# A change to a kernel

A Trainium2 kernel in raw Bass. Each change is traced through the code before it is run; then its result is given, and at the end why.

## The inputs

From the reference program:

~~~python
D_MODEL = 1024
BATCH = 1
SEQ = 2048
DEPTH = 2
DEC_BATCH = 1
DEC_SEQ = 32
PAST_LEN = 1024
CHUNK = 64
N_HEADS = 16
HEAD_DIM = 64
N_KV_HEADS = 4
GQA_GROUP = N_HEADS // N_KV_HEADS
ATTN_WIDTH = N_HEADS * HEAD_DIM
KV_WIDTH = N_KV_HEADS * HEAD_DIM
WINDOW = 128
WINDOW_CHUNKS = WINDOW // CHUNK
POOL_WIDTH = D_MODEL
POOL_WINDOWS = (2, 4, 8, 16)
N_POOL_GROUPS = len(POOL_WINDOWS)
POOL_GROUP_WIDTH = POOL_WIDTH // N_POOL_GROUPS
POOL_HIST = max(POOL_WINDOWS) - 1
N_POOL_LAYERS = (DEPTH + 1) // 2
N_ATTN_LAYERS = DEPTH // 2
NORM_EPS = 1e-6
MASK_VALUE = -1e30
kernel_name = "chunk_streaming_pool_swa_hybrid_step"
_drawn_inputs = setup_inputs
def setup_inputs(seed: int = 0) -> dict:
    key = jax.random.key(seed)
    ks = jax.random.split(key, 18)
    nrm = jax.random.normal
    f32 = jnp.float32
    return {
        "x_prompt": nrm(ks[0], (BATCH, SEQ, D_MODEL), f32),
        "x_sample": nrm(ks[1], (DEC_BATCH, DEC_SEQ, D_MODEL), f32),
        "c_prompt": nrm(ks[2], (BATCH, D_MODEL), f32),
        "c_sample": nrm(ks[3], (DEC_BATCH, D_MODEL), f32),
        "cache_pool": nrm(ks[4], (N_POOL_LAYERS, DEC_BATCH, POOL_HIST, POOL_WIDTH), f32),
        "cache_k": nrm(ks[5], (N_ATTN_LAYERS, DEC_BATCH, min(WINDOW, PAST_LEN), N_KV_HEADS, HEAD_DIM), f32),
        "cache_v": nrm(ks[6], (N_ATTN_LAYERS, DEC_BATCH, min(WINDOW, PAST_LEN), N_KV_HEADS, HEAD_DIM), f32),
        "norm_g": 1.0 + 0.1 * nrm(ks[7], (DEPTH, D_MODEL), f32),
        "ada_w": 0.5 * D_MODEL ** -0.5 * nrm(ks[8], (DEPTH, D_MODEL, 3 * D_MODEL), f32),
        "ada_b": 0.02 * nrm(ks[9], (DEPTH, 3 * D_MODEL), f32),
        "pool_w_in": D_MODEL ** -0.5 * nrm(ks[10], (N_POOL_LAYERS, D_MODEL, 2 * POOL_WIDTH), f32),
        "pool_w_grp": POOL_GROUP_WIDTH ** -0.5 * nrm(ks[11], (N_POOL_LAYERS, N_POOL_GROUPS, POOL_GROUP_WIDTH, POOL_GROUP_WIDTH), f32),
        "pool_scale": 1.0 + 0.1 * nrm(ks[12], (N_POOL_LAYERS, POOL_WIDTH), f32),
        "pool_w_out": POOL_WIDTH ** -0.5 * nrm(ks[13], (N_POOL_LAYERS, POOL_WIDTH, D_MODEL), f32),
        "attn_w_in": D_MODEL ** -0.5 * nrm(ks[14], (N_ATTN_LAYERS, D_MODEL, 2 * ATTN_WIDTH + 2 * KV_WIDTH), f32),
        "attn_sinks": nrm(ks[15], (N_ATTN_LAYERS, N_HEADS), f32),
        "attn_w_out": ATTN_WIDTH ** -0.5 * nrm(ks[16], (N_ATTN_LAYERS, ATTN_WIDTH, D_MODEL), f32),
        "final_g": 1.0 + 0.1 * nrm(ks[17], (D_MODEL,), f32),
    }
def setup_inputs(seed=0):
    import zlib
    import numpy as np
    out = dict(_drawn_inputs(seed))
    spreads = {}
    factors = {'cache_pool': 2.731, 'pool_scale': 3.215, 'attn_sinks': 8.0}
    for name, (base, spread) in spreads.items():
        noise = np.random.default_rng([zlib.crc32(name.encode()), seed]).standard_normal(out[name].shape)
        drawn = base * np.exp(spread * noise) if base else spread * noise
        out[name] = __import__('jax').numpy.asarray(drawn.astype(out[name].dtype))
    for name, factor in factors.items():
        out[name] = (out[name] * factor).astype(out[name].dtype)
    return out
~~~

## The kernel

This version passes the check below. Parts that the changes do not touch are left out, as marked.

~~~python
from contextlib import ExitStack
import concourse.bass as bass
from concourse import mybir
F32 = mybir.dt.float32
F32R = mybir.dt.float32r
I32 = mybir.dt.int32
ALU = mybir.AluOpType
ACT = mybir.ActivationFunctionType
AX_X = mybir.AxisListType.X
P = 128
D_MODEL = 1024
KT = D_MODEL // P
SEQ = 2048
PART = 512
PARTS = SEQ // PART
SAMPLE = 32
COLS = PART + SAMPLE
TILES = PART // P
GROUPS = 4
WINDOWS = (2, 4, 8, 16)
HIST = 16
HEADS = 16
HEAD_DIM = 64
WINDOW = 128
EPS = 1e-6
BIG = 1e33
RING = 4
AHEAD = 2
LANDING = 4
CHUNKS = 4
SHIFT = 2
LOWEST = -3e38
U_PROMPT = 2 * HIST
U_SAMPLE = U_PROMPT + PART + 2 * HIST
U_COLS = U_SAMPLE + SAMPLE
S_COLS = HIST + PART + HIST + SAMPLE
K_CACHE = WINDOW + PART
K_NEW = K_CACHE + WINDOW
K_COLS = K_NEW + SAMPLE
R_ADA_B, R_NORM, R_FINAL, R_POOL, R_C, R_ALL = 0, 48, 64, 72, 80, 96
def slope(h):
    return 2.0 ** (-8.0 * (h + 1) / HEADS)
def spans(c0, w):
    out = []
    if c0 < PART:
        out.append((c0, min(w, PART - c0), 0))
    if c0 + w > PART:
        s = max(c0, PART)
        out.append((s, c0 + w - s, 1))
    return out
class Schedule:
    def __init__(self):
        self.tiles, self.units, self.items, self.steps = [], [], [], []
        self.last_unit = {}
        self.mods = [(0, 1), (0, 0), (0, 2), (1, 1), (1, 0), (1, 2)]
        self.first = 2 * KT
        self.ada_next = 0
        self.splits = 0
        self.stage = 0
        for p in range(PARTS):
            self.pool(p)
            self.stage += 1
        for p in range(PARTS):
            self.attention(p)
            self.stage += 1
        names = {}
        for j, t in enumerate(self.tiles):
            names.setdefault(t, []).append(j)
        self.home = [names[t][0] for t in self.tiles]
# ... lines 70 to 78 left out
        for u in self.units:
            for kind in (u["kind"], "proj" if u["kind"] in ("u", "gate", "kv", "q", "agate") else None,
                         "anygate" if u["kind"] in ("gate", "agate") else None):
                if kind:
                    u["nth_" + kind] = seen.get(kind, 0) + 1
                    seen[kind] = seen.get(kind, 0) + 1
    def split_to(self, j):
        while self.splits <= j:
            self.steps.append(("W", self.splits))
            self.splits += 1
    def tile(self, name):
        self.tiles.append(name)
        return len(self.tiles) - 1
    def group(self, p, j, kind, **more):
        made = []
        for b, (c0, w) in enumerate(self.blocks(p)):
            self.units.append(dict(u=len(self.units), s=self.stage, p=p, j=j, kind=kind, b=b, c0=c0, w=w, **more))
            made.append(len(self.units) - 1)
        self.last_unit[j] = made[-1]
        return made
    def project(self, u, k_from=0, k_to=KT, split=None):
        self.steps.append(("U", u, k_from, k_to))
        if k_to == KT and self.units[u]["b"] == 0:
            self.split_to((self.units[u]["j"] if split is None else split) + AHEAD)
    def ada(self, count=1):
        for _ in range(count):
            i = self.ada_next
            self.ada_next += 1
            self.steps.append(("ADA", i))
            if i % KT == KT - 1:
                self.steps.append(("MR", i // KT))
    def blocks(self, p):
        return [(0, COLS // 2), (COLS // 2, COLS // 2)] if p == 0 else [(0, PART)]
    def out_rows(self, p):
        return ([TILES] if p == 0 else []) + list(range(TILES))
    def pool(self, p):
        s = self.steps
        n_tok = TILES + (p == 0)
        if p == 0:
            for t in range(2):
                s.append(("XL", p, t))
# ... lines 120 to 138 left out
        pending = []
        def emit(us):
            for u in us:
                self.project(u)
# ... lines 143 to 154 left out
        for g in range(GROUPS):
            for i in range(2):
                emit(self.group(p, self.tile(("pin", 2 * g + i)), "u", n=2 * g + i, g=g, i=i))
                if g < 2:
                    self.ada(1)
                elif g == 2 and i:
                    self.ada(1)
                if i == 1:
                    s.append(("PL", p, g, 0))
            late = []
            for i in range(2):
                us = self.group(p, self.tile(("pin", KT + 2 * g + i)), "gate", n=KT + 2 * g + i, g=g, i=i)
                for u in us:
                    self.project(u)
                    s.append(("E1", u))
                    if i == 0 and u == us[0]:
                        s.extend([("PQ", p, g, 0), ("PL", p, g, 1)])
                    s.extend(late)
                    late = [("E2", u)]
# ... lines 174 to 177 left out
                        self.ada(1)
                    else:
                        s.append(("MT", 2 + p))
                        if p == 2:
                            s.append(("SH", 1))
            j = self.tile(("grp", g))
            for m in range(2):
                for u in self.group(p, j, "z", n=2 * g + m, g=g, m=m):
                    self.project(u)
                    s.extend(late)
                    late = [("E1", u)]
            s.extend(late)
        if p in (0, PARTS - 1):
            s.append(("PS", p))
        behind = {}
        if p + 1 < PARTS:
            begin = [[("XL", p + 1, 0), ("XL", p + 1, 1)]]
            turn = [[("XS", p + 1, t), ("XT", p + 1, t)] for t in range(TILES)]
            more = [[("XL", p + 1, t)] for t in (2, 3)]
            heads = [("HS", p + 1, k) for k in range(KT)]
            behind = {2: turn[0] + more[0], 3: turn[1] + more[1], 4: turn[2], 5: turn[3] + [("NA", p + 1, 0)] + heads[:4],
                      6: heads[4:] + [("NB", p + 1)]}
        else:
            begin, behind = self.next_attention(0)
        self.out_units("pout", 0, p, begin + [(0, 0, 6), (1, 0, 6), (2, 0, 6)], behind)
    def next_attention(self, p):
        heads = [("HS", PARTS + p, k) for k in range(KT)]
        return [[("XA", p)]], {3: heads[:2], 4: heads[2:4], 5: heads[4:6] + [("DG", p)], 6: heads[6:] + [("NB", PARTS + p)]}
    def out_units(self, name, layer, p, plan, behind):
        s = self.steps
        order = []
        for n in range(KT):
            j = self.tile((name, n))
            us = self.group(p, j, "out", n=n, layer=layer)
            fresh = us if len(order) >= 3 else us[3 - len(order):] if len(order) + len(us) > 3 else []
            before = len(order)
            order.extend(us)
            if before < 3 <= len(order):
                done = [0, 0, 0]
                for x in plan:
                    if isinstance(x, list):
                        s.extend(x)
                        continue
                    i, k0, k1 = x
                    s.append(("U", order[i], k0, k1))
                    done[i] = k1
                    if i == 0 and k0 == 0:
                        self.split_to(j + (1 if p else 2))
                for i in range(3):
                    self.project(order[i], done[i])
                    s.append(("E1", order[i]))
                    self.split_to(j + AHEAD)
            for u in fresh:
                self.project(u)
                s.append(("E1", u))
            if layer == 0 and n:
                s.append(("XM", p, n - 1))
            s.extend(behind.get(n, []))
        if layer == 0:
            s.append(("XM", p, KT - 1))
    def attention(self, p):
        s = self.steps
        kinds = [(0, 1), (2, 3)] + ([(4,)] if p == 0 else [])
        queue, to_norm = [None, None, None], []
        leave = [[("NA", PARTS - 1, 1)]]
        if p:
            rows = [[("FT", p - 1, t), ("FO", p - 1, t)] for t in self.out_rows(p - 1)]
            leave = [[("NA", p - 1, 2)] + rows[0] + rows[1]] + rows[2:]
        def item(g, hp, tiles):
            a = len(self.items)
            self.items.append(dict(a=a, p=p, g=g, hp=hp, tiles=tiles, sample=tiles == (4,)))
            return a
        def slot(a, evacs=(), before=(), after=()):
            first, second = [e for e in evacs if e[0] == "E1"], [e for e in evacs if e[0] == "E2"]
            out = list(before)
            if a is not None:
                if self.items[a]["tiles"][0] == 0 and (self.items[a]["g"], self.items[a]["hp"]) != (0, 0):
                    out.append(("BI", p, self.items[a]["g"], self.items[a]["hp"]))
                out.append(("S", a))
            c, b = queue[0], queue[1]
            out += [("PV", c)] if c is not None else []
            out += first + to_norm + second
            out += [("OG", c)] if c is not None else []
            out += [("TR", b), ("PH", b)] if b is not None else []
            out += [("SM", a)] if a is not None else []
            out += [("YH", c)] if c is not None else []
            out += [("EX", a)] if a is not None else []
            out += [("PLO", b)] if b is not None else []
            out += [("YL", c)] if c is not None else []
            to_norm[:] = [("SR", a)] if a is not None else []
            out += list(after)
            queue.append(a)
            queue.pop(0)
            return out
# ... lines 272 to 277 left out
        for g in range(GROUPS):
            n = 2 * KT + 5 * g
            for what, tile, kind, ks, more in (
# ... lines 281 to 287 left out
                us = self.group(p, self.tile(tile), kind, **more)
                for b, u in enumerate(us):
                    self.project(u)
                    at = places.get((what, b))
                    a = new[at] if at is not None and new else None
                    before = [("VT", p, g)] if (what, b) == (("q0", 0) if p else ("q1", 0)) else []
                    s.extend(slot(a, [(e, u) for e in ks], before, [("KS", p, g)] if what == "kv" and u == us[-1] else []))
                    if leave:
                        s.extend(leave.pop(0))
        tail = [new[at] for (what, b), at in places.items() if what in ("kv", "q0")]
        drain = [slot(a) for a in tail + [None, None, None]]
        plan = [(0, 0, 6), drain[0], (1, 0, 6), drain[1], (2, 0, 4), drain[2], (2, 4, 6)]
        if p == 0:
            plan.append(drain[3])
        plan += [(0, 6, 7), drain[-1], (1, 6, 7), (2, 6, 7)]
        behind = {}
        if p + 1 < PARTS:
            begin, behind = self.next_attention(p + 1)
            plan = begin + plan
        self.out_units("aout", 1, p, plan, behind)
        if p + 1 == PARTS:
            s.append(("NA", p, 2))
            for t in self.out_rows(p):
                s.append(("FT", p, t))
            for t in self.out_rows(p):
                s.append(("FO", p, t))
def trunk_kernel(nc, I, O):
    sched = Schedule()
    tiles, units, items, steps = sched.tiles, sched.units, sched.items, sched.steps
    with ExitStack() as ctx:
        def sb(name, shape, dt=F32):
            return ctx.enter_context(nc.sbuf_tensor(name, shape, dt))
        def ps(name, shape):
            return ctx.enter_context(nc.psum_tensor(name, shape, F32))
        def sem(name):
            return ctx.enter_context(nc.semaphore(name))
# ... lines 324 to 326 left out
        y_hi, y_lo = sb("y_hi", [P, KT, COLS], F32R), sb("y_lo", [P, KT, COLS], F32R)
        w_hi = sb("w_hi", [P, RING, KT * P], F32R)
        with nc.sbuf_tensor("w_raw", [P, RING, KT * P], F32) as w_raw:
# ... lines 330 to 336 left out
        with nc.sbuf_tensor("chunks", [P, CHUNKS, 1024], F32) as chunks:
# ... lines 338 to 343 left out
        acc = sb("acc", [P, COLS])
        sq = sb("sq", [P, COLS])
# ... lines 346 to 358 left out
        wb = sb("wb", [P, 2 * KT + 5 * GROUPS, 2])
        half_ps = sb("half_ps", [P, KT])
# ... lines 361 to 381 left out
        ps_u = [ps(f"ps_u{i}", [P, 512]) for i in range(3)]
        ps_s, ps_t, ps_o = ps("ps_s", [P, 2, 512]), ps("ps_t", [P, 2, 512]), ps("ps_o", [P, 512])
# ... lines 384 to 407 left out
        y_ready, yz_hi, yz_lo = sem("y_ready"), sem("yz_hi"), sem("yz_lo")
        x_new, sq_ready, acc_ready, x_scaled = sem("x_new"), sem("sq_ready"), sem("acc_ready"), sem("x_scaled")
# ... lines 410 to 426 left out
        w_hi_dram = nc.dram_tensor("w_hi_kept", (len(kept), P, KT * P), F32, kind="Internal").ap()
        w_lo_dram = nc.dram_tensor("w_lo_kept", (len(kept), P, KT * P), F32, kind="Internal").ap()
        x_mid = nc.dram_tensor("x_mid", (PARTS, P, KT, COLS), F32, kind="Internal").ap()
        def own(j):
            return home[j] == j
        def splits(j):
            return sum(1 for i in kept if i <= j)
        def keeps(j):
            return sum(1 for i in kept if i <= j and i % RING == j % RING)
        def fetches(j):
            return sum(1 for i in range(j + 1) if i % RING == j % RING and not own(i))
        def tile_used(eng, j):
            eng.wait_ge(unit_done, sched.last_unit[j] + 1)
        first = sched.first
        mod_at = {m: i + 1 for i, m in enumerate(sched.mods)}
        def ada_slot(i):
            return (i % LANDING, i // LANDING + 1) if i < first else (LANDING + (i - first) % CHUNKS, (i - first) // CHUNKS + 1)
        def bank_of(u):
            return ps_u[u["u"] % 3][:, shifts(u):512]
        def shifts(u):
            return SHIFT if u["p"] == 0 and u["b"] == 0 and u["kind"] in ("u", "gate", "kv", "q", "agate") else 0
        loads, per_slot = [], [0] * RING
        for j, t in enumerate(tiles):
            if own(j):
                per_slot[j % RING] += 32 if t[0] == "kv" else 16
            loads.append(per_slot[j % RING])
        width = [2 * 2 * P if t[0] == "grp" else KT * P for t in tiles]
        def x_of(p):
            return x_odd if p % 2 else x_even
        def x_halves(p, t):
            if p:
                return ("act", "dve")
            return ("act", "act") if t % 2 == 0 else ("dve", "dve")
# ... lines 460 to 468 left out
        def ft_bank(p, t):
            return "s" if ft_nth[(p, t)] == 0 or (p == PARTS - 1 and ft_nth[(p, t)] % 2 == 0) else "t"
# ... lines 471 to 477 left out
        def nat_free(eng, key):
            before = sum(nat_size[k] for k in nat_order[:nat_order.index(key)])
            if before:
                eng.wait_ge(nat_stored, before)
        def rows_stored(eng, i, n):
            count = len([m for m in range(n) if m % 4 == i])
            if count:
                eng.wait_ge(y_stored[i], 16 * count)
        norm_order = [s[1:] for s in steps if s[0] == "NA"]
        def norms(p, r):
            return norm_order.index((p, r)) + 1
        def summed(p, r):
            return p + 1 if r == 1 else PARTS + p + 1
        def x_row(p, t):
            return x_in if p == 0 else work
        def part_stored(eng, p):
            for i in range(4):
                rows_stored(eng, i, ft_at[(p, TILES - 1)] + 1)
        def out_row(p, t):
            if t == TILES:
                return silu_g[:, :, :].rearrange("p a c -> p (a c)")[:, 0:D_MODEL].rearrange("p (k c) -> p k c", k=KT)
            return x_of(p)[:, :, t * P:(t + 1) * P]
        def cols(p):
            return COLS if p == 0 else PART
        def tok_span(t):
            return (COLS - P, P - SAMPLE) if t == TILES else (t * P, 0)
        def x_banks(p, t):
            return (ps_t[:, 0, :], ps_t[:, 1, :]) if t % 2 else (ps_s[:, 0, :], ps_s[:, 1, :])
        def item_blocks(it):
            out = []
            for n, t in enumerate(it["tiles"]):
                for e in range(2):
                    out.append((2 * n + e, t, e, WINDOW if (it["p"] == 0 and t == 0) else 0))
            return out
        def span_of(it):
            if it["sample"]:
                return 0, 4 * SAMPLE
            return (256 if (it["p"] == 0 and it["tiles"][0] == 0) else 0), 1024
# ... lines 516 to 521 left out
        def _(sp):
# ... lines 523 to 546 left out
            def keep_tile(j):
                sp.wait_ge(w_hi_ready, splits(j))
                sp.wait_ge(w_lo_ready, splits(j))
                n, i = width[j], kept.index(j)
                sp.dma_start(w_hi_dram[i, :, 0:n], w_hi[:, j % RING, 0:n].bitcast(F32)).then_inc(w_kept[j % RING], 16)
                sp.dma_start(w_lo_dram[i, :, 0:n], w_lo[:, j % RING, 0:n].bitcast(F32)).then_inc(w_kept[j % RING], 16)
            def fetch_tile(j):
                i, n = kept.index(home[j]), width[j]
                tile_used(sp, j - RING)
                sp.wait_ge(w_kept[home[j] % RING], 32 * keeps(home[j]))
                if own(j - RING):
                    sp.wait_ge(w_kept[j % RING], 32 * keeps(j - RING))
                sp.dma_start(w_hi[:, j % RING, 0:n].bitcast(F32), w_hi_dram[i, :, 0:n]).then_inc(w_fetched[j % RING], 16)
                sp.dma_start(w_lo[:, j % RING, 0:n].bitcast(F32), w_lo_dram[i, :, 0:n]).then_inc(w_fetched[j % RING], 16)
            def load_ada(i):
                l, what = sched.mods[i // KT]
                half, pair = divmod(i % KT, 4)
                slot, nth = ada_slot(i)
                if i >= first + CHUNKS:
                    sp.wait_ge(ada_done, i - CHUNKS + 1)
                elif LANDING <= i < first:
                    sp.wait_ge(ada_done, i - LANDING + 1)
                at = what * D_MODEL + half * 512
                sp.dma_start(landing[slot].rearrange("p (k n) -> p k n", k=2),
                             I["ada_w"][l].rearrange("(k p) n -> p k n", p=P)[:, 2 * pair:2 * pair + 2, at:at + 512]).then_inc(ada_loaded[slot], 16)
# ... lines 572 to 584 left out
            for st in steps:
# ... lines 586 to 603 left out
                elif st[0] == "XM":
                    _, p, n = st
                    sp.wait_ge(x_new, out_unit[(p, 0, n)]["nth_out"])
                    sp.dma_start(x_mid[p, :, n, 0:cols(p)], x_of(p)[:, n, 0:cols(p)]).then_inc(mid_stored[p % 2], 16)
                elif st[0] == "XA":
# ... lines 609 to 663 left out
        def _(pe):
            free = {"s": [], "t": [], "o": []}
            def claim(bank, *readers):
                for s, v in free[bank]:
                    pe.wait_ge(s, v)
                free[bank] = list(readers)
            def split_product(out, pairs, first=True, final=True):
                n = 3 * len(pairs) + (not final)
                i = 0 if first else 1
                n += i
                for whi, wlo, xhi, xlo in pairs:
                    for w, x in ((whi, xhi), (whi, xlo), (wlo, xhi)):
                        last = nc.tensor.matmul(out, w, x, start=(i == 0), stop=(i == n - 1))
                        i += 1
                return last
# ... lines 679 to 684 left out
            for st in steps:
# ... lines 686 to 738 left out
                elif kind == "NB":
                    stage = st[1]
                    claim("t", (rb_ready, stage + 1))
                    pe.wait_ge(diag_ready, stage + 1)
                    last = nc.tensor.matmul(ps_t[:, 0, :], ones[:, :], flat[:, 0:PART], start=True, stop=True)
                    if stage % PARTS == 0:
                        last = nc.tensor.matmul(ps_t[:, 1, 0:SAMPLE], ones[:, :], diag[:, TILES, P - SAMPLE:P],
                                                start=True, stop=True)
                    last.then_inc(rstd_spread, 1)
                elif kind == "U":
                    u, k_from, k_to = units[st[1]], st[2], st[3]
                    p, j, c0, w = u["p"], u["j"], u["c0"], u["w"]
                    if u["u"] == 0:
                        pe.wait_ge(mod_ready, 1)
                    if u["u"] in (1, 2):
                        pe.wait_ge(mod_rows_ready, u["u"])
                    if u["u"] >= 3:
                        v = units[u["u"] - 3]
                        if v["kind"] in ("u", "kv"):
                            pe.wait_ge(biased, v["nth_proj"])
                        elif v["kind"] in ("gate", "agate"):
                            pe.wait_ge(gate_ready, v["nth_anygate"])
                        elif v["kind"] == "q":
                            pe.wait_ge(q_lo_ready, v["nth_q"])
                        elif v["kind"] == "z":
                            pe.wait_ge(y_ready, v["nth_z"])
                        else:
                            pe.wait_ge(x_new, v["nth_out"])
                    if own(j):
                        pe.wait_ge(w_hi_ready, splits(j))
                        pe.wait_ge(w_lo_ready, splits(j))
                    else:
                        pe.wait_ge(w_fetched[j % RING], 32 * fetches(j))
                    bank = ps_u[u["u"] % 3]
                    slot = j % RING
                    if u["kind"] == "z":
                        pe.wait_ge(pooled_hi, 8 * p + 2 * u["g"] + 2)
                        pe.wait_ge(pooled_lo, 8 * p + 2 * u["g"] + 2)
                        at = [2 * P * k + P * u["m"] for k in range(2)]
                        last = split_product(bank[:, 0:w], [
                            (w_hi[:, slot, a:a + P], w_lo[:, slot, a:a + P], q_st[:, k, c0:c0 + w], q_st[:, 2 + k, c0:c0 + w])
                            for k, a in enumerate(at)])
                    else:
                        if u["kind"] == "out":
                            xh, xl = y_hi, y_lo
                        else:
                            xh, xl = h_all_hi, h_all_lo
                            c0, w = c0 + SHIFT - shifts(u), w + shifts(u)
                            if shifts(u):
                                pe.wait_ge(shift_ready, 1 if u["kind"] in ("u", "gate") else 2)
                        for k in range(k_from, k_to):
                            if u["kind"] != "out":
# ... lines 791 to 793 left out
                            elif u["layer"] == 0:
                                n = z_until[(p, k)]
                                pe.wait_ge(yz_hi, n)
                                pe.wait_ge(yz_lo, n)
                            else:
                                n = item_until[(p, k)]
# ... lines 800 to 813 left out
                elif kind == "VT":
                    _, p, g = st
                    n = GROUPS * p + g + 1
                    claim("s", (v_lo_ready, n))
                    pe.wait_ge(biased, next(u["nth_proj"] for u in reversed(units)
                                            if u["kind"] == "kv" and u["p"] == p and u["g"] == g))
                    pe.wait_ge(k_prev, n)
# ... lines 821 to 903 left out
        def _(dve):
            n_chain = [0]
            def link(ins):
                n_chain[0] += 1
                ins.then_inc(dve_chain, 1)
                dve.wait_ge(dve_chain, n_chain[0])
            V = nc.vector
# ... lines 911 to 932 left out
            link(V.scalar_tensor_tensor(out=c_s[:, :], in0=c_t[:, :], scalar=1.0, in1=prm[:, R_C:R_C + 16], op0=ALU.add, op1=ALU.mult))
            V.tensor_scalar(c_wide[:, :, 0:2], c_pairs, 0.5, None, ALU.mult).then_inc(c_ready, 1)
            link(V.tensor_scalar(half_ps[:, :], prm[:, R_POOL:R_POOL + KT], 0.5, None, ALU.mult))
            for st in steps:
# ... lines 937 to 957 left out
                elif kind == "SH":
                    l = st[1]
                    if l:
                        dve.wait_ge(unit_done, 1 + next(u["u"] for u in reversed(units) if u["kind"] == "gate" and u["p"] == 0))
                    link(V.tensor_copy(h_all_hi[:, :, 0:SHIFT], mod[:, l, 0:KT, :]))
                    V.tensor_tensor(h_all_lo[:, :, 0:SHIFT], mod[:, l, 0:KT, :], h_all_hi[:, :, 0:SHIFT].bitcast(F32),
                                    ALU.subtract).then_inc(shift_ready, 1)
                elif kind == "XT":
                    _, p, t = st
# ... lines 967 to 978 left out
                elif kind == "HS":
                    _, stage, k = st
                    l, p = divmod(stage, PARTS)
                    dve.wait_ge(h_hi_ready, KT * stage + k + 1)
                    if l:
                        dve.wait_ge(mid_loaded, 32 * (p + 1))
# ... lines 985 to 1018 left out
                    V.tensor_tensor(diag[:, 0:nt, :], ident[:, :].unsqueeze(1).to_broadcast([P, nt, P]),
                                    rstd_mid[:, p, 0:nt].unsqueeze(2).to_broadcast([P, nt, P]), ALU.mult).then_inc(diag_ready, 1)
                elif kind == "E1":
                    u = units[st[1]]
                    p, c0, w, k = u["p"], u["c0"], u["w"], u["kind"]
                    bank = bank_of(u)
                    dve.wait_ge(unit_done, u["u"] + 1)
                    if k in ("u", "gate", "kv", "q", "agate"):
                        if p == 0 and u["b"] == 0:
                            V.tensor_copy(wb[:, u["n"], :], ps_u[u["u"] % 3][:, 0:SHIFT])
                        dve.wait_ge(rb_ready, u["s"] + 1)
                        V.tensor_tensor(bank[:, 0:w], bank[:, 0:w], rstd_b[:, c0:c0 + w], ALU.mult).then_inc(scaled, 1)
                    elif k == "z":
                        i = u["m"]
                        gates = [x for x in units if x["kind"] == "gate" and x["p"] == p and x["g"] == u["g"] and x["i"] == i and x["b"] == u["b"]]
                        dve.wait_ge(gate_ready, gates[0]["nth_anygate"])
                        if u["nth_z"] > 1:
                            dve.wait_ge(yz_hi, u["nth_z"] - 1)
                            dve.wait_ge(yz_lo, u["nth_z"] - 1)
                        V.scalar_tensor_tensor(out=acc[:, c0:c0 + w], in0=bank[:, 0:w], scalar=half_ps[:, u["n"]:u["n"] + 1],
                                               in1=silu_g[:, i, c0:c0 + w], op0=ALU.mult, op1=ALU.mult).then_inc(y_ready, 1)
                        dve.wait_ge(yz_hi, u["nth_z"])
                        dve.wait_ge(y_ready, u["nth_z"])
                        V.tensor_tensor(y_lo[:, u["n"], c0:c0 + w], acc[:, c0:c0 + w], y_hi[:, u["n"], c0:c0 + w].bitcast(F32),
                                        ALU.subtract).then_inc(yz_lo, 1)
                    else:
                        l, n = u["layer"], u["n"]
                        for c, ww, v in spans(c0, w):
                            last = V.scalar_tensor_tensor(out=x_of(p)[:, n, c:c + ww], in0=bank[:, c - c0:c - c0 + ww],
                                                          scalar=mod[:, l, 2 * KT + n, v:v + 1], in1=x_of(p)[:, n, c:c + ww],
                                                          op0=ALU.mult, op1=ALU.add)
                        last.then_inc(x_new, 1)
                elif kind == "E2":
                    u = units[st[1]]
                    p, c0, w, k = u["p"], u["c0"], u["w"], u["kind"]
                    bank = bank_of(u)
                    if k in ("gate", "agate"):
                        dve.wait_ge(tanh_ready, u["nth_anygate"])
                        V.scalar_tensor_tensor(out=silu_g[:, u["i"], c0:c0 + w], in0=silu_g[:, u["i"], c0:c0 + w], scalar=1.0,
                                               in1=bank[:, 0:w], op0=ALU.add, op1=ALU.mult).then_inc(gate_ready, 1)
                    elif k == "q":
                        dve.wait_ge(q_hi_ready, u["nth_q"])
                        for e in range(2):
                            q = q_st[:, 2 * u["i"] + e, c0:c0 + w]
                            last = V.tensor_tensor(q[64:128], bank[64 * e:64 * e + 64, 0:w], q[0:64].bitcast(F32), ALU.subtract)
                        last.then_inc(q_lo_ready, 1)
                elif kind == "PL":
                    _, p, g, i = st
                    n = 8 * p + 2 * g + i
                    row, wdw = u_rows[i], WINDOWS[g]
                    dve.wait_ge(biased, next(x["nth_proj"] for x in reversed(units)
                                             if x["kind"] == "u" and x["p"] == p and x["g"] == g and x["i"] == i))
                    V.memset(row[:, 0:HIST], 0.0)
# ... lines 1072 to 1095 left out
                    V.scalar_tensor_tensor(out=sq[:, first_col:PART], in0=win[:, HIST + first_col:HIST + PART], scalar=1.0 / wdw,
                                           in1=row[:, U_PROMPT + first_col:U_PROMPT + PART], op0=ALU.mult, op1=ALU.subtract).then_inc(pooled_ready, 1)
                elif kind == "PQ":
                    _, p, g, i = st
# ... lines 1100 to 1102 left out
                    V.tensor_tensor(q_st[:, 2 + i, 0:cols(p)], sq[:, 0:cols(p)], q_st[:, i, 0:cols(p)].bitcast(F32),
                                    ALU.subtract).then_inc(pooled_lo, 1)
                elif kind == "KS":
                    _, p, g = st
                    d, n = g % 2, GROUPS * p + g + 1
                    dve.wait_ge(biased, next(u["nth_proj"] for u in reversed(units)
                                             if u["kind"] == "kv" and u["p"] == p and u["g"] == g))
                    if n > 1:
# ... lines 1111 to 1113 left out
                    else:
                        dve.wait_ge(ada_done, KT * len(sched.mods))
                    if p:
                        link(V.tensor_copy(kv_t[:, 0:WINDOW], kv_keep[:, g, :]))
# ... lines 1118 to 1126 left out
                elif kind == "VT":
# ... lines 1128 to 1146 left out
                    V.tensor_tensor(v_st[:, d, a:TILES + 1, 64:128], src[:, 0:m, 64:128],
                                    v_st[:, d, a:TILES + 1, 0:64].bitcast(F32), ALU.subtract).then_inc(v_lo_ready, 1)
                    dve.wait_ge(v_lo_ready, n)
                    a, e = (0, K_CACHE) if p else (WINDOW, K_COLS)
# ... lines 1151 to 1223 left out
        def _(act):
            A = nc.scalar.activation
# ... lines 1226 to 1229 left out
            for st in steps:
# ... lines 1231 to 1235 left out
                elif kind == "MR":
# ... lines 1237 to 1240 left out
                    else:
                        act.wait_ge(prm_turned, 2)
                    A(mod_rows, mod_bank[m], ACT.Copy).then_inc(mod_rows_ready, 1)
                elif kind == "XT":
                    _, p, t = st
# ... lines 1246 to 1274 left out
                elif kind == "HS":
                    _, stage, k = st
                    l, p = divmod(stage, PARTS)
                    if k == 0:
# ... lines 1279 to 1284 left out
                        if stage:
                            act.wait_ge(unit_done, 1 + next(u["u"] for u in reversed(units) if u["kind"] in ("gate", "agate") and u["s"] == stage - 1))
                    for c, w, v in spans(0, cols(p)):
                        last = A(h_hi[:, k, c:c + w], x_of(p)[:, k, c:c + w], ACT.Copy, scale=gain[:, l, k, v:v + 1])
                    last.then_inc(h_hi_ready, 1)
                elif kind == "NB":
                    stage = st[1]
                    act.wait_ge(rstd_spread, stage + 1)
                    if stage:
                        act.wait_ge(scaled, max(u["nth_proj"] for u in units if "nth_proj" in u and u["s"] < stage))
                    last = A(rstd_b[:, 0:PART], ps_t[:, 0, :], ACT.Copy)
                    if stage % PARTS == 0:
                        last = A(rstd_b[:, PART:COLS], ps_t[:, 1, 0:SAMPLE], ACT.Copy)
                    last.then_inc(rb_ready, 1)
                elif kind == "E1":
# ... lines 1300 to 1302 left out
                    if k in ("u", "gate", "kv", "q", "agate"):
# ... lines 1304 to 1327 left out
                        if k in ("gate", "agate"):
                            act.wait_ge(biased, u["nth_proj"])
                            if k == "gate":
                                n = 8 * p + 2 * u["g"] + u["i"]
                                before = [x for x in units if x["kind"] == "z" and 8 * x["p"] + x["n"] < n - 1 + 0 and x["u"] < u["u"]]
                                if before:
                                    act.wait_ge(y_ready, before[-1]["nth_z"])
                            else:
                                act.wait_ge(y_ready, sum(1 for x in units if x["kind"] == "z"))
                                if p == 1 and u["g"] == 0:
                                    rows_stored(act, ft_at[(0, TILES)] % 4, ft_at[(0, TILES)] + 1)
                                before = [x["a"] for x in items if x["hp"] == u["i"] and (x["p"], x["g"]) < (p, u["g"])]
                                if before:
                                    act.wait_ge(og_ready, before[-1] + 1)
                            A(silu_g[:, u["i"], c0:c0 + w], bank[:, 0:w], ACT.Tanh, scale=0.5).then_inc(tanh_ready, 1)
                        elif k == "q":
                            act.wait_ge(biased, u["nth_proj"])
                            before = [x["a"] for x in items if x["hp"] == u["i"] and (x["p"], x["g"]) < (p, u["g"])]
                            if before:
                                act.wait_ge(s_ready, before[-1] + 1)
                            for e in range(2):
                                last = A(q_st[0:64, 2 * u["i"] + e, c0:c0 + w], bank[64 * e:64 * e + 64, 0:w], ACT.Copy)
                            last.then_inc(q_hi_ready, 1)
                    elif k == "z":
                        act.wait_ge(y_ready, u["nth_z"])
                        A(y_hi[:, u["n"], c0:c0 + w], acc[:, c0:c0 + w], ACT.Copy).then_inc(yz_hi, 1)
                    else:
                        l, n = u["layer"], u["n"]
                        if u["b"] == len(sched.blocks(p)) - 1:
                            act.wait_ge(x_new, u["nth_out"])
                            i = KT * u["s"] + n
                            if u["s"]:
                                act.wait_ge(ssum_done, u["s"])
                            if n:
                                act.wait_ge(acc_ready, u["s"] * (KT - 1) + n)
                            elif l == 0:
                                act.wait_ge(yz_lo, sum(1 for x in units if x["kind"] == "z" and x["p"] <= p))
                            else:
                                act.wait_ge(yo_lo, sum(1 for x in items if x["p"] <= p))
                                act.wait_ge(og_ready, sum(1 for x in items if x["p"] <= p))
                            A(sq[:, 0:cols(p)], x_of(p)[:, n, 0:cols(p)], ACT.Square).then_inc(sq_ready, 1)
                            if l:
                                act.wait_ge(sq_ready, i + 1)
                                A(x_of(p)[:, n, 0:cols(p)], x_of(p)[:, n, 0:cols(p)], ACT.Copy,
                                  scale=prm[:, R_FINAL + n:R_FINAL + n + 1]).then_inc(x_scaled, 1)
                elif kind == "PL":
                    _, p, g, i = st
                    n = 8 * p + 2 * g + i
                    act.wait_ge(pooled_ready, n + 1)
                    A(q_st[:, i, 0:cols(p)], sq[:, 0:cols(p)], ACT.Copy).then_inc(pooled_hi, 1)
                elif kind == "PS":
                    p = st[1]
                    act.wait_ge(state_turned, 1 if p == 0 else 2)
                    nat_free(act, ("state", p))
                    A(nat[:, :], ps_o[:, 0:P], ACT.Copy).then_inc(state_nat, 1)
                elif kind == "KS":
                    _, p, g = st
# ... lines 1385 to 1387 left out
                    if before:
                        act.wait_ge(s_ready, before[-1] + 1)
                    if n == 1:
                        act.wait_ge(ada_done, KT * len(sched.mods))
                    a = 0 if p else WINDOW
                    last = A(k_hi[0:64, d, a:K_CACHE], kv_t[0:64, a:K_CACHE], ACT.Copy)
# ... lines 1394 to 1396 left out
                elif kind == "VT":
# ... lines 1398 to 1401 left out
                    if before:
                        act.wait_ge(pv_done, before[-1] + 1)
                    src = s_flat.rearrange("p (b c) -> p b c", c=P)
                    a = 0 if p else 1
# ... lines 1406 to 1415 left out
                    a, e = (0, K_CACHE) if p else (WINDOW, K_COLS)
                    A(k_hi[64:128, d, a:e], k_hi[0:64, d, a:e].bitcast(F32), ACT.Copy).then_inc(k_hi_ready, 1)
                elif kind == "EX":
                    it = items[st[1]]
# ... lines 1420 to 1429 left out
                elif kind == "PH":
# ... lines 1431 to 1435 left out
                    o, e = span_of(it)
                    A(pt_hi[:, o:e], t_flat[:, o:e], ACT.Copy).then_inc(pt_hi_ready, 1)
                elif kind == "OG":
                    it = items[st[1]]
# ... lines 1440 to 1444 left out
                    act.wait_ge(ssum_done, PARTS + p)
                    A(h_half[:, 0:n], ps_o[64:128, 0:n], ACT.Copy).then_inc(half_ready, 1)
                elif kind == "YH":
                    it = items[st[1]]
# ... lines 1449 to 1451 left out
                    nt = len(it["tiles"])
                    A(y_hi[:, 2 * it["g"] + it["hp"], tok:tok + nt * q], og[:, 0:nt * q], ACT.Copy).then_inc(yo_hi, 1)
                elif kind == "FO":
                    _, p, t = st
# ... lines 1456 to 1466 left out
        def _(pool):
            G = nc.gpsimd
# ... lines 1469 to 1555 left out
_INS = ['x_prompt', 'x_sample', 'c_prompt', 'c_sample', 'cache_pool', 'cache_k', 'cache_v', 'norm_g', 'ada_w', 'ada_b',
        'pool_w_in', 'pool_w_grp', 'pool_scale', 'pool_w_out', 'attn_w_in', 'attn_sinks', 'attn_w_out', 'final_g']
_KV = (1, 1, WINDOW, 4, HEAD_DIM)
_OUTS = [(1, SEQ, D_MODEL), (1, SAMPLE, D_MODEL), (1, 1, HIST - 1, D_MODEL), _KV, _KV, (1, 1, HIST - 1, D_MODEL), _KV, _KV]
def kernel(**inputs):
# ... lines 1561 to 1565 left out
    for name in _INS:
        a = _np.ascontiguousarray(inputs[name])
        arrays[f"in_{name}_dram"] = a
        ins[name] = nc.dram_tensor(f"in_{name}_dram", a.shape, mybir.dt.from_np(a.dtype), kind="ExternalInput").ap()
    outs = [nc.dram_tensor(f"out_{i}_dram", shape, F32, kind="ExternalOutput").ap() for i, shape in enumerate(_OUTS)]
# ... lines 1571 to 1574 left out
~~~

## The check

Each version is built for the chip and then run in the instruction-level simulator with its race detector on. The run must end, and the outputs must be finite and agree with the reference within bounds. A version can fail by a data race, a semaphore race, a deadlock, NaN or inf, wrong values, a read of memory that it has not written, or a refusal by the build. The simulator fills memory that was never written with NaN and refuses most reads of bytes that still belong to an earlier tile.

## Change 1, to the kernel above

~~~diff
--- before.py
+++ after.py
@@ -57,6 +57,7 @@
         self.ada_next = 0
         self.splits = 0
         self.stage = 0
+        self.rotation, self.last_in = 0, {}
         for p in range(PARTS):
             self.pool(p)
             self.stage += 1
@@ -92,8 +93,17 @@
     def group(self, p, j, kind, **more):
         made = []
         for b, (c0, w) in enumerate(self.blocks(p)):
-            self.units.append(dict(u=len(self.units), s=self.stage, p=p, j=j, kind=kind, b=b, c0=c0, w=w, **more))
-            made.append(len(self.units) - 1)
+            u = len(self.units)
+            if kind == "out" and more["layer"] and len(self.opened) in self.extra_banks(p):
+                bank = len(self.opened)
+            else:
+                bank = self.rotation
+                self.rotation = (self.rotation + 1) % 3
+            if kind == "out" and more["layer"]:
+                self.opened.append(u)
+            self.units.append(dict(u=u, s=self.stage, p=p, j=j, kind=kind, b=b, c0=c0, w=w, bank=bank, prev=self.last_in.get(bank), **more))
+            self.last_in[bank] = u
+            made.append(u)
         self.last_unit[j] = made[-1]
         return made
     def project(self, u, k_from=0, k_to=KT, split=None):
@@ -107,6 +117,8 @@
             self.steps.append(("ADA", i))
             if i % KT == KT - 1:
                 self.steps.append(("MR", i // KT))
+    def extra_banks(self, p):
+        return (3,) if p else (3, 4)
     def blocks(self, p):
         return [(0, COLS // 2), (COLS // 2, COLS // 2)] if p == 0 else [(0, PART)]
     def out_rows(self, p):
@@ -161,7 +173,7 @@
                     self.ada(1)
                 if i == 1:
                     s.append(("PL", p, g, 0))
-            late = []
+            late, lower = [], []
             for i in range(2):
                 us = self.group(p, self.tile(("pin", KT + 2 * g + i)), "gate", n=KT + 2 * g + i, g=g, i=i)
                 for u in us:
@@ -184,9 +196,10 @@
             for m in range(2):
                 for u in self.group(p, j, "z", n=2 * g + m, g=g, m=m):
                     self.project(u)
-                    s.extend(late)
+                    s.extend(late + lower)
+                    lower = [("E2", u - 1)] if late[0][0] == "E1" else []
                     late = [("E1", u)]
-            s.extend(late)
+            s.extend(late + lower + [("E2", late[0][1])])
         if p in (0, PARTS - 1):
             s.append(("PS", p))
         behind = {}
@@ -206,14 +219,15 @@
     def out_units(self, name, layer, p, plan, behind):
         s = self.steps
         order = []
+        top = 3 + len(self.extra_banks(p)) if layer else 3
         for n in range(KT):
             j = self.tile((name, n))
             us = self.group(p, j, "out", n=n, layer=layer)
-            fresh = us if len(order) >= 3 else us[3 - len(order):] if len(order) + len(us) > 3 else []
+            fresh = us if len(order) >= top else us[top - len(order):] if len(order) + len(us) > top else []
             before = len(order)
             order.extend(us)
-            if before < 3 <= len(order):
-                done = [0, 0, 0]
+            if before < top <= len(order):
+                done = [0] * top
                 for x in plan:
                     if isinstance(x, list):
                         s.extend(x)
@@ -222,11 +236,12 @@
                     s.append(("U", order[i], k0, k1))
                     done[i] = k1
                     if i == 0 and k0 == 0:
-                        self.split_to(j + (1 if p else 2))
-                for i in range(3):
+                        self.split_to(self.units[order[0]]["j"] + 3)
+                for i in range(top):
                     self.project(order[i], done[i])
                     s.append(("E1", order[i]))
-                    self.split_to(j + AHEAD)
+                    if layer == 0:
+                        self.split_to(j + AHEAD)
             for u in fresh:
                 self.project(u)
                 s.append(("E1", u))
@@ -237,6 +252,7 @@
             s.append(("XM", p, KT - 1))
     def attention(self, p):
         s = self.steps
+        self.opened = []
         kinds = [(0, 1), (2, 3)] + ([(4,)] if p == 0 else [])
         queue, to_norm = [None, None, None], []
         leave = [[("NA", PARTS - 1, 1)]]
@@ -296,10 +312,10 @@
                         s.extend(leave.pop(0))
         tail = [new[at] for (what, b), at in places.items() if what in ("kv", "q0")]
         drain = [slot(a) for a in tail + [None, None, None]]
-        plan = [(0, 0, 6), drain[0], (1, 0, 6), drain[1], (2, 0, 4), drain[2], (2, 4, 6)]
+        plan = [(0, 0, 6), drain[0], (1, 0, 6), drain[1], (2, 0, 6), drain[2], (3, 0, 6)]
         if p == 0:
-            plan.append(drain[3])
-        plan += [(0, 6, 7), drain[-1], (1, 6, 7), (2, 6, 7)]
+            plan += [drain[3], (4, 0, 6)]
+        plan += [(0, 6, 7), drain[-1], (1, 6, 7), (2, 6, 7), (3, 6, 7)]
         behind = {}
         if p + 1 < PARTS:
             begin, behind = self.next_attention(p + 1)
@@ -442,7 +458,7 @@
         def ada_slot(i):
             return (i % LANDING, i // LANDING + 1) if i < first else (LANDING + (i - first) % CHUNKS, (i - first) // CHUNKS + 1)
         def bank_of(u):
-            return ps_u[u["u"] % 3][:, shifts(u):512]
+            return ps_u[u["bank"]][:, shifts(u):512] if u["bank"] < 3 else ps_s[:, u["bank"] - 3, :]
         def shifts(u):
             return SHIFT if u["p"] == 0 and u["b"] == 0 and u["kind"] in ("u", "gate", "kv", "q", "agate") else 0
         loads, per_slot = [], [0] * RING
@@ -497,6 +513,8 @@
             if t == TILES:
                 return silu_g[:, :, :].rearrange("p a c -> p (a c)")[:, 0:D_MODEL].rearrange("p (k c) -> p k c", k=KT)
             return x_of(p)[:, :, t * P:(t + 1) * P]
+        def z_buf(u):
+            return sq if u["m"] else acc
         def cols(p):
             return COLS if p == 0 else PART
         def tok_span(t):
@@ -752,8 +770,11 @@
                         pe.wait_ge(mod_ready, 1)
                     if u["u"] in (1, 2):
                         pe.wait_ge(mod_rows_ready, u["u"])
-                    if u["u"] >= 3:
-                        v = units[u["u"] - 3]
+                    if u["bank"] >= 3:
+                        if k_from == 0 and u["bank"] == 3:
+                            claim("s", *[(x_new, x["nth_out"]) for x in units if x["s"] == u["s"] and x["bank"] >= 3])
+                    elif u["prev"] is not None:
+                        v = units[u["prev"]]
                         if v["kind"] in ("u", "kv"):
                             pe.wait_ge(biased, v["nth_proj"])
                         elif v["kind"] in ("gate", "agate"):
@@ -769,7 +790,7 @@
                         pe.wait_ge(w_lo_ready, splits(j))
                     else:
                         pe.wait_ge(w_fetched[j % RING], 32 * fetches(j))
-                    bank = ps_u[u["u"] % 3]
+                    bank = ps_u[u["bank"]] if u["bank"] < 3 else ps_s[:, u["bank"] - 3, :]
                     slot = j % RING
                     if u["kind"] == "z":
                         pe.wait_ge(pooled_hi, 8 * p + 2 * u["g"] + 2)
@@ -1025,22 +1046,15 @@
                     dve.wait_ge(unit_done, u["u"] + 1)
                     if k in ("u", "gate", "kv", "q", "agate"):
                         if p == 0 and u["b"] == 0:
-                            V.tensor_copy(wb[:, u["n"], :], ps_u[u["u"] % 3][:, 0:SHIFT])
+                            V.tensor_copy(wb[:, u["n"], :], ps_u[u["bank"]][:, 0:SHIFT])
                         dve.wait_ge(rb_ready, u["s"] + 1)
                         V.tensor_tensor(bank[:, 0:w], bank[:, 0:w], rstd_b[:, c0:c0 + w], ALU.mult).then_inc(scaled, 1)
                     elif k == "z":
                         i = u["m"]
                         gates = [x for x in units if x["kind"] == "gate" and x["p"] == p and x["g"] == u["g"] and x["i"] == i and x["b"] == u["b"]]
                         dve.wait_ge(gate_ready, gates[0]["nth_anygate"])
-                        if u["nth_z"] > 1:
-                            dve.wait_ge(yz_hi, u["nth_z"] - 1)
-                            dve.wait_ge(yz_lo, u["nth_z"] - 1)
-                        V.scalar_tensor_tensor(out=acc[:, c0:c0 + w], in0=bank[:, 0:w], scalar=half_ps[:, u["n"]:u["n"] + 1],
+                        V.scalar_tensor_tensor(out=z_buf(u)[:, c0:c0 + w], in0=bank[:, 0:w], scalar=half_ps[:, u["n"]:u["n"] + 1],
                                                in1=silu_g[:, i, c0:c0 + w], op0=ALU.mult, op1=ALU.mult).then_inc(y_ready, 1)
-                        dve.wait_ge(yz_hi, u["nth_z"])
-                        dve.wait_ge(y_ready, u["nth_z"])
-                        V.tensor_tensor(y_lo[:, u["n"], c0:c0 + w], acc[:, c0:c0 + w], y_hi[:, u["n"], c0:c0 + w].bitcast(F32),
-                                        ALU.subtract).then_inc(yz_lo, 1)
                     else:
                         l, n = u["layer"], u["n"]
                         for c, ww, v in spans(c0, w):
@@ -1052,7 +1066,12 @@
                     u = units[st[1]]
                     p, c0, w, k = u["p"], u["c0"], u["w"], u["kind"]
                     bank = bank_of(u)
-                    if k in ("gate", "agate"):
+                    if k == "z":
+                        dve.wait_ge(yz_hi, u["nth_z"])
+                        dve.wait_ge(y_ready, u["nth_z"])
+                        V.tensor_tensor(y_lo[:, u["n"], c0:c0 + w], z_buf(u)[:, c0:c0 + w], y_hi[:, u["n"], c0:c0 + w].bitcast(F32),
+                                        ALU.subtract).then_inc(yz_lo, 1)
+                    elif k in ("gate", "agate"):
                         dve.wait_ge(tanh_ready, u["nth_anygate"])
                         V.scalar_tensor_tensor(out=silu_g[:, u["i"], c0:c0 + w], in0=silu_g[:, u["i"], c0:c0 + w], scalar=1.0,
                                                in1=bank[:, 0:w], op0=ALU.add, op1=ALU.mult).then_inc(gate_ready, 1)
@@ -1350,7 +1369,7 @@
                             last.then_inc(q_hi_ready, 1)
                     elif k == "z":
                         act.wait_ge(y_ready, u["nth_z"])
-                        A(y_hi[:, u["n"], c0:c0 + w], acc[:, c0:c0 + w], ACT.Copy).then_inc(yz_hi, 1)
+                        A(y_hi[:, u["n"], c0:c0 + w], z_buf(u)[:, c0:c0 + w], ACT.Copy).then_inc(yz_hi, 1)
                     else:
                         l, n = u["layer"], u["n"]
                         if u["b"] == len(sched.blocks(p)) - 1:
~~~

### Trace

1. The diff in order.
   - `__init__` adds `rotation` and `last_in`.
   - `group` gives each unit `bank` and `prev`.
   - `extra_banks` returns 3, or 3 and 4 at p = 0. These map to the two halves of `ps_s`.
   - `pool` adds `lower` and schedules E2 steps for z units.
   - `out_units` opens `top` units (in layer 1: 4, or 5 at p = 0) and changes the `split_to` calls.
   - `attention` resets `opened` and has a new plan.
   - `bank_of`, the PE bank choice and the `wb` copy use `u["bank"]`. The PE wait uses `prev`, or `claim("s", ...)`.
   - `z_buf` selects `sq` for m = 1 and `acc` for m = 0. The DVE E1 for z loses the two `nth_z - 1` waits, and the subtract moves to E2. ACT reads `z_buf(u)`.

2. Bank numbers. Before the first layer-1 out unit, every unit takes `self.rotation`, so bank = u % 3. Units 0, 1 and 2 stay in banks 0, 1 and 2, and their `mod_ready`/`mod_rows_ready` waits still fit. In layer 1 at p = 0, opened indices 0, 1, 2 take rotation banks, 3 and 4 take banks 3 and 4, and 5 returns to the bank of index 0. Its `prev` is index 0, giving `x_new >= nth_out`. At p > 0, index 3 takes bank 3 and index 4 reuses index 0's bank. The first unit of the next stage has as `prev` the true last unit of its bank. That unit's evacuation step always precedes it, since `slot` or the out loop emits it directly after the projection. The `wb` copy is layer-independent: it indexes `u["bank"]`, the bank that PE wrote. `more["layer"]` is evaluated only for `kind == "out"`, and `opened` exists because `attention` sets it.

3. Does opening five units match the loops? p = 0 has two units per tile: after n = 1 `order` has 4, after n = 2 it has 6. `before = 4 < 5 <= 6`, and `fresh = us[1:]` is unit 5. p > 0: n = 3 gives `3 < 4 <= 4`, and fresh is `us[1:]`, empty. `done = [0] * top` covers plan index 4; its entry stops at 6, so `project(order[4], 6)` runs k 6 and 7. Completion is in order 0, 1, 2, 3, 4, so `unit_done` still counts by u.

4. Does the ring of four weight slots hold? At the first U, `split_to(units[order[0]]["j"] + 3)` reaches j0+3. For layer 0 the old values were (j0+2)+1 and (j0+1)+2, the same number. Tile j0+3 replaces j0-1, whose last unit is already issued. At p > 0 no `out` tile is its own: `fetch_tile` waits with `tile_used(sp, j - RING)` before it refills a slot, and PE waits for `w_fetched`. At p = 0, order[4] has b = 0 and tile j0+2, so W j0+4 comes after both units of j0. Tile j0+3 for n = 3 is already split. At p = 0 no tile is read before its W step, and no W precedes the last user it displaces. `load_tile` is left out; its W order is unchanged.

5. Could the plan make PE wait for a later step? `(2, 0, 6)` now precedes `drain[2]`. Its k = 4, 5 waits use `item_until[(p, k)]`, which does not depend on the unit, and `(0, 0, 6)` already met the same values before `drain[0]`. `(3, 6, 7)` comes after `(0, 6, 7)` and needs the same k = 6 count. Step k = 7 follows `drain[-1]`.

6. Is `ps_s` free at bank 3? The old plan implies 5 drains at p = 0 and 4 afterwards, so the tail has two items or one. S then sits in `drain[0]` and `drain[1]` at most; `drain[2]` has `a = None`. `(3, 0, 6)` follows `drain[2]`. Its `claim("s", ...)` waits for the registered readers of the last scores; their step, SM, is emitted by then. The S handler that registers them is left out.

7. Does a later claim of "s" come before the new readers can run? The recorded readers are `x_new` at the `nth_out` of each unit in bank 3 or 4 (two units at p = 0, one at p > 0). From `drain[3]` on there are only TR, PH, PV, OG, YH and YL steps; PH reads `t_flat` and OG's output path is separate from the scores. `NB` claims "t". `VT` and the next S come in the next stage, after E1 of these units. At p = 0 bank 4 is first written after bank 3's claim on the same PE queue, and that claim covers the whole of "s". Each half is `[P, 512]` fp32, 2 KiB, one bank. A `start=True` in one half clears only its own zero region, as the Trainium skill says in its PSUM page, so the open sums in the other banks keep their bits. DVE E1 reads the same half through `bank_of`.

8. The z order at p = 0, with z0..z3. `late` enters as the last gate E2. The emitted order is: E2 gate; E1 z0; E1 z1, E2 z0; E1 z2, E2 z1; then E1 z3, E2 z2, E2 z3. At p > 0: E1 z0, then E1 z1, E2 z0, E2 z1. Every z gets one E2, in order, so `yz_lo` keeps its `nth_z` meaning, and `u - 1` is always the preceding z. `late` is never empty, as the gate loop sets it.

9. The removed waits protected `acc`. z0 and z1 use different columns of `acc`; z2 and z3 use different columns of `sq`. At p > 0, z0 uses `acc` and z1 uses `sq`. The next write of `acc` is in the following group. ACT's reads are ordered before it by E2's `dve.wait_ge(yz_hi, u["nth_z"])`. DVE's own read precedes it on its strict FIFO queue, with the next group's semaphore waits on later DVE work in between. E2's read after write is closed by `dve.wait_ge(y_ready, u["nth_z"])`.

10. `sq` is also the pooling result. Can z2 overwrite it before PL and PQ have read it? PE waits for `pooled_hi` and `pooled_lo` at 8p+2g+2 before the z product, and DVE E1 waits for `unit_done`. Both reads are therefore complete. Can PL of group g+1 overwrite `sq` while ACT reads it for z3? E2 z3 waits for `yz_hi` and precedes that PL on DVE. PL's middle is left out, but its visible result write to `sq` is after E2 in program order.

11. After the last group, ACT writes `sq` with Square. At n = 0 it waits for `yz_lo` over all z units up to p, which also implies `yz_hi`. Pool's accumulation into `acc` follows `sq_ready`, hence all z reads. `z_until` waits on PE come after every E2 step, so no cycle appears. Operands stay legal: `sq` and `acc` are both `[P, COLS]` fp32 in SBUF, and no allocation grows.

12. Weighing: no fault was followed to a failure. The riskiest new access is PE writing `ps_s` for banks 3 and 4, closed by `claim("s", ...)` at bank 3 with both `x_new` readers recorded. Next is `sq` as a z buffer, closed by the `pooled_hi`/`pooled_lo` waits and E2's `yz_hi` wait. What remains uncertain is in left-out lines, such as the S handler's readers. The forecast is that the version passes.

Verdict before the run: it passes the check (chance of passing: 85 in 100).

### Result

The version passed the check. It also gave the right result on a Trainium2 chip.

## Why change 1 passed

A near version deadlocked:

~~~text
DeadlockException: Deadlock detected!
simulate(): machine quiescent with 6 timeline(s) still parked — deadlock:
  Core 0: ACT waits for SP, SP waits for ACT.
  Core 0: ACT is stuck at I-22255 (Activation, kernel.py:1253): raw_loaded0 (Sem104) is 224 and must be >= 240. SP I-999 (DMACopy, kernel.py:556) would add 16, but comes 4 instructions after I-994, where SP is stuck.
  Core 0: SP is stuck at I-994 (EventSemaphore, just before kernel.py:568): w_hi_ready (Sem130) is 52 and must be >= 53. ACT I-22255 (Activation, kernel.py:1253) would add 1, but ACT is stuck at it; 3 more instructions would add to it.
[cut]
~~~

From that version to this one:

~~~diff
--- before.py
+++ after.py
@@ -241,5 +241,6 @@
                     self.project(order[i], done[i])
                     s.append(("E1", order[i]))
-                    self.split_to(j + AHEAD)
+                    if layer == 0:
+                        self.split_to(j + AHEAD)
             for u in fresh:
                 self.project(u)
~~~

The easiest place to break is the look-ahead in the four-slot weight ring. At layer 1, p = 0, `out_units` opens five units, two per tile, so the last tile is j = j0+2. The near version calls `self.split_to(j + AHEAD)` right after order[0], which emits W j0+4. That tile needs the slot of j0, whose second unit order[1] is still unfinished.

The message fits. Before `aout` there are 28 pool tiles and 20 attention tiles of their own, so the 53rd split is j0+4, and the "3 more instructions" are n = 5, 6, 7. With 28 tiles per stage, j0 = 4·28+20 = 132 and j0+4 = 136, both slot 0, as in `raw_loaded0`. ACT waits for that load, and SP waits for that split before it issues the load. That SP issues the keep ahead of the load because the W came early is likely, since its step handlers are left out.

`if layer == 0:` leaves layer 1 to the call inside `project`, which is j0+2 after order[0], j0+3 after order[2] and j0+4 only after order[4], when both units of j0 are done. The rule comes from the code and the message.

The trace in hindsight. The forecast was right. Step 4 decided it: it places W j0+4 after both units of j0, which is exactly the order that the near version lost.

Step 3 has one false detail: for p > 0, "fresh is `us[1:]`, empty". With `len(order)` 3, `len(us)` 1 and `top` 4, the test 3 + 1 > 4 fails, so the `else []` branch is taken; nothing changes downstream. Step 7's list of the steps from `drain[3]` on is also incomplete: at p = 0 `slot` emits `("PLO", b)` there too, for the same item as TR and PH. The PLO handler is left out, so the printed code does not show what it reads.

Step 6 inferred the drain lengths 5 and 4 from the old plan and rested on the left-out S handler. Step 7's claim about OG's path, step 10's PL middle and step 11's Pool accumulation also rested on left-out lines. The clean run settles these doubts for the simulator, and the chip run gave right results.

To carry over. When a change opens more accumulations at once, recompute each prefetch call made from the loop's last tile: the slot it claims must belong to a tile whose every block has already been completed in step order.
